# A change to a kernel

A Trainium2 kernel in Tile. Each change is traced through the code before it is run; then its result is given, and at the end why.

## The inputs

From the reference program:

~~~python
D_MODEL = 1024
BATCH = 1
SEQ = 512
DEPTH = 1
A_HEADS = 8
A_DK = 128
A_DV = D_MODEL // A_HEADS
A_QK = A_HEADS * A_DK
A_V = A_HEADS * A_DV
B_HEADS = 4
B_DK = (D_MODEL // 2) // B_HEADS
B_DV = D_MODEL // B_HEADS
B_QK = B_HEADS * B_DK
B_V = B_HEADS * B_DV
GLA_RANK = 16
GLA_TAU = 16.0
CHUNK = 64
N_EXPERTS = 32
TOP_K = 4
D_FF = D_MODEL
SWIGLU_LIMIT = 7.0
SWIGLU_ALPHA = 1.702
MOE_BLOCK = 128
PLE_DIM = 256
LN_EPS = 1e-5
RMS_EPS = 1e-6
DN_ALPHA = (2.0 * DEPTH) ** 0.25
DN_BETA = (8.0 * DEPTH) ** -0.25
IN_SIZES = (A_QK, A_QK, A_V, A_V, B_QK, B_QK, B_V, B_V, GLA_RANK, D_MODEL, D_MODEL)
D_IN = sum(IN_SIZES)
kernel_name = 'hybrid_hgrn2_gla_moe_block'
_first_inputs = setup_inputs
_narrow_inputs = setup_inputs
~~~

The reference program's inputs, by name, type and shape:

~~~text
x: float32 [1, 512, 1024]
p: float32 [1, 1, 512, 256]
emb_ln_g: float32 [1024]
emb_ln_b: float32 [1024]
hgrn_lb: float32 [2, 1024]
w_in: float32 [1, 1024, 9232]
w_gla_up: float32 [1, 16, 512]
b_gla_up: float32 [1, 512]
norm_a_g: float32 [1, 128]
norm_b_g: float32 [1, 256]
w_proj_a: float32 [1, 1024, 1024]
w_proj_b: float32 [1, 1024, 1024]
w_out: float32 [1, 1024, 1024]
ln_mix_g: float32 [1, 1024]
ln_mix_b: float32 [1, 1024]
w_router: float32 [1, 1024, 32]
b_router: float32 [1, 32]
w_gate_up: float32 [1, 32, 1024, 2048]
b_gate_up: float32 [1, 32, 2048]
w_down: float32 [1, 32, 1024, 1024]
b_down: float32 [1, 32, 1024]
w_ple_gate: float32 [1, 1024, 1024]
w_ple_proj: float32 [1, 256, 1024]
ln_moe_g: float32 [1, 1024]
ln_moe_b: float32 [1, 1024]
~~~

## The kernel

This version passes the check below. Parts that the changes do not touch are left out, as marked.

~~~python
import math
from contextlib import ExitStack, nullcontext
import concourse.bass as bass
import concourse.tile as tile
from concourse import mybir
from concourse._compat import with_exitstack
from concourse.masks import make_identity
F32 = mybir.dt.float32
F32R = mybir.dt.float32r
BF16 = mybir.dt.bfloat16
I32 = mybir.dt.int32
U32 = mybir.dt.uint32
# ... lines 13 to 16 left out
PSUM = bass.MemoryType.PSUM
DRAM = bass.MemoryType.DRAM
P = 128
S = 512
NT = S // P
D = 1024
KD = D // P
NE = 32
TOPK = 4
DFF = 1024
LIMIT = 7.0
SW_ALPHA = 1.702
LN_EPS = 1e-5
RMS_EPS = 1e-6
ALPHA = 2.0 ** 0.25
QSCALE = 128.0 ** -0.5
OFF_QA, OFF_FA, OFF_IA, OFF_GA = 0, 1024, 2048, 3072
OFF_QB, OFF_KB, OFF_VB, OFF_RB = 4096, 4608, 5120, 6144
# ... lines 35 to 43 stand in the diff
RING3 = 2
# ... lines 45 to 55 stand in the diff
AFTER = 2
# ... lines 57 to 70 stand in the diff
    v_, s_, g_, t_ = nc.vector, nc.scalar, nc.gpsimd, nc.tensor
    def col(vec, n):
        return vec.rearrange("(n p) -> p n", p=P)
    def rowb(vec):
        return vec.rearrange("(o d) -> o d", o=1).to_broadcast([P, vec.shape[0]])
    x = a["x"][0]
    w_in = a["w_in"][0]
    dram = ctx.enter_context(tc.tile_pool(name="dram", bufs=1, space=DRAM))
# ... lines 79 to 83 left out
    h2_d = dram.tile([S, D], F32, name="h2_d")
    y_d = dram.tile([S + P, D], F32, name="y_d")
    b_d = dram.tile([3 * NE, 3 * D], BF16, name="b_d")
    const = ctx.enter_context(tc.tile_pool(name="const", bufs=1, side="left"))
    split = ctx.enter_context(tc.tile_pool(name="split", bufs=3, side="left"))
    ring = ctx.enter_context(tc.tile_pool(name="ring", bufs=3, side="left"))
    vg_pool = ctx.enter_context(tc.tile_pool(name="vg", bufs=3, side="left"))
    hT = ctx.enter_context(tc.tile_pool(name="hT", bufs=4, side="left"))
    psm = ctx.enter_context(tc.tile_pool(name="psm", bufs=4, space=PSUM))
# ... lines 93 to 96 left out
    sp = start.enter_context(tc.tile_pool(name="start", bufs=2, side="right"))
# ... lines 98 to 100 left out
        xt = sp.tile([P, D], F32, name="xt", tag="xt", bufs=4)
# ... lines 102 to 110 left out
            raw = ring.tile([P, 4, 512], F32, name="raw", tag="raw")
# ... lines 112 to 116 left out
    ident = const.tile([P, P], F32, name="ident")
    make_identity(nc, ident)
    mhalf = const.tile([P, NT], F32, name="mhalf")
    v_.memset(mhalf, -0.5)
    ones_f = const.tile([P, P], F32, name="ones_f")
    v_.memset(ones_f, 1.0)
    def broadcast_row(dst, row):
        for i in range(2):
            pt = psm.tile([P, 512], F32, name="pbr", tag="att")
            t_.matmul(pt, ones_f[0:1, :], row[:, i * 512:(i + 1) * 512], start=True, stop=True)
            s_.activation(dst[:, i * 512:(i + 1) * 512], pt, AF.Copy)
    ahead = [SPLIT_AHEAD]
# ... lines 129 to 136 stand in the diff
        return hi, lo
    def mm3(items):
        for ps, (xh, xl), (wh, wl), start, stop, keep in items:
            for x, st in ((xl, start), (xh, False)):
                t_.matmul(ps, wh if keep else x, x if keep else wh, start=st, stop=False)
        for ps, (xh, xl), (wh, wl), start, stop, keep in items:
            t_.matmul(ps, wl if keep else xh, xh if keep else wl, start=False, stop=stop)
    def project(ps_pool, wap, ncols, act, mode, evac, raws=(), tiles=range(NT)):
        blocks = range(ncols // P) if mode == "T" else tiles
# ... lines 146 to 148 left out
        ps = [ps_pool.tile([P, 512], F32, name="proj", tag="proj", bufs=4) for _ in blocks]
# ... lines 150 to 153 left out
                raw = ring.tile([P, kper, ncols], F32, name="raw", tag="raw")
# ... lines 155 to 171 left out
    def row_stats(pool, src, m=P, keep=lambda ins: ins, bufs=1):
        st = pool.tile([m, 2, 6], F32, name="ln_st", tag="ln_st")
        for i in range(2):
            keep(v_.bn_stats(st[:, i, :], src[:, i * 512:(i + 1) * 512]))
        mv = pool.tile([m, 2], F32, name="ln_mv", tag="ln_mv", bufs=bufs)
        keep(v_.bn_aggr(mv, st))
        rs = pool.tile([m, 1], F32, name="ln_rs", tag="ln_rs", bufs=bufs)
        keep(v_.tensor_scalar(rs, mv[:, 1:2], LN_EPS, None, op0=ALU.add))
        g_.tensor_tensor(rs, rs, mhalf[:m, 0:1], op=ALU.pow)
        return mv[:, 0:1], rs
    def normed(dst, src, stats, gb, bb, keep=lambda ins: ins):
        mean, rs = stats
        keep(v_.scalar_tensor_tensor(dst, src, mean, gb, op0=ALU.subtract, op1=ALU.mult))
        keep(v_.scalar_tensor_tensor(dst, dst, rs, bb, op0=ALU.mult, op1=ALU.add))
    def layer_norm(pool, dst, src, gb, bb, m=P):
# ... lines 187 to 193 left out
        for half in range(2):
            pt = psm.tile([P, 4, P], F32, name="pt", tag="att")
# ... lines 196 to 207 left out
    att = ExitStack()
    ap_ = att.enter_context(tc.tile_pool(name="attn", bufs=2, side="right"))
# ... lines 210 to 216 left out
    g_.affine_select(cmask_f, ones_f, pattern=[[1, P]], base=0, channel_multiplier=-1,
                     compare_op=ALU.is_ge, fill=0.0)
# ... lines 219 to 260 left out
        first, last = bs[:, :, 0], bs[:, :, sub - 1]
        r2 = ap_.tile([P, ns], F32, name="r2", tag="r2")
        v_.tensor_tensor(r2, first, last, op=ALU.add)
# ... lines 264 to 268 left out
        s_.activation(qt, en, AF.Exp, scale=gs)
        s_.activation(en, en, AF.Exp, scale=-gs)
        v_.tensor_tensor(qt, qt, q, op=ALU.mult)
        v_.scalar_tensor_tensor(en, k, kmul, en, op0=ALU.mult, op1=ALU.mult)
# ... lines 273 to 303 left out
        for lv, half in enumerate((0, 1, 2, 4, 8, 16, 32, 64)):
# ... lines 305 to 383 left out
                po = psm.tile([P, 512], F32, name="po", tag="att")
# ... lines 385 to 404 left out
                pt = psm.tile([P, 512], F32, name="pt", tag="att")
# ... lines 406 to 439 left out
        bs, ks, qs, vg = {}, {}, {}, {}
# ... lines 441 to 458 left out
        st = {}
# ... lines 460 to 499 left out
        v_.tensor_reduce(fm, flags, axis=AX.X, op=ALU.max)
        v_.tensor_scalar(fm, fm, 1.0, None, op0=ALU.is_gt)
# ... lines 502 to 506 left out
    def join_a(oT):
        for c in range(2):
            gate = (gate_b, gt)[c]
            nc.sync.dma_start(gate, ga_d[4 * c:4 * c + 4].rearrange("i p t -> p i t"))
            def ev(i, ps):
                v_.tensor_tensor(gate[:, i, :], ps, gate[:, i, :], op=ALU.mult)
                if i % 2:
                    g_.dma_start(m1_d[4 * c + i - 1:4 * c + i + 1].rearrange("i p t -> p i t"), gate[:, i - 1:i + 1, :])
            project(psm, a["w_proj_a"][0][:, c * 512:(c + 1) * 512], 512, lambda k: oT[k], "T", ev)
# ... lines 516 to 523 stand in the diff
        v_.tensor_tensor(lrl[:, :, :16], lrw, f32(lrh[:, :, :16]), op=ALU.subtract)
        pl = psm.tile([P, 512], F32, name="pl", tag="proj", bufs=4)
        for k in range(KD):
            xh, xl = h_act(k)
            mm3([(pl, (xh, xl), (lrh[:, k, :], lrl[:, k, :]), k == 0, k == KD - 1, True)])
# ... lines 529 to 532 left out
        bs, ks, qs, vg = {}, {}, {}, {}
        for h in range(4):
            pg = psm.tile([P, 512], F32, name="pg", tag="att")
# ... lines 536 to 559 left out
        st = {}
# ... lines 561 to 610 left out
    last = part_a(None, oTa)
# ... lines 612 to 619 left out
        for u, dst in enumerate((vt, gt)):
# ... lines 621 to 623 left out
    with tc.If(wide[0] > 0):
        with tc.tile_pool(name="rob", bufs=1, side="right") as rp:
# ... lines 626 to 648 left out
    rtc = ctx.enter_context(tc.tile_pool(name="rtc", bufs=1, side="right"))
    ep = ctx.enter_context(tc.tile_pool(name="ep", bufs=1, side="right"))
    h2x = ExitStack()
    h2p = h2x.enter_context(tc.tile_pool(name="h2p", bufs=1, side="right"))
    K4 = NT * TOPK
    brt = rtc.tile([1, NE], F32, name="brt")
    wrw = h2p.tile([P, KD, NE], F32, name="wrw")
    iota_e = rtc.tile([P, NE], F32, name="iota_e")
    iota_s = rtc.tile([P, P], F32, name="iota_s")
    pcol = rtc.tile([P, 1], F32, name="pcol")
# ... lines 659 to 667 stand in the diff
    tixf = rtc.tile([P, NT, TOPK], F32, name="tixf")
    mask = rtc.tile([P, NT, NE], F32, name="mask")
    mask_b = rtc.tile([P, NT, NE], BF16, name="mask_b")
# ... lines 671 to 683 stand in the diff
        nc.gpsimd.dma_start(wrw, a["w_router"][0].rearrange("(k p) e -> p k e", p=P))
        nc.gpsimd.dma_start(brt, a["b_router"][0].rearrange("(o e) -> o e", o=1))
        g_.iota(iota_e, pattern=[[1, NE]], base=0, channel_multiplier=0, allow_small_or_imprecise_dtypes=True)
# ... lines 687 to 710 stand in the diff
            for n in range(NT):
                t_.matmul(pv[:, e, :], ohs[:, n, e, :], ids[:, n, :], start=(n == 0), stop=(n == NT - 1))
        tb = pool.tile([P, ne, 3], F32, name="tb", tag="tb")
# ... lines 714 to 729 stand in the diff
        v_.tensor_tensor(ws, ws, tw[:, :, 2], op=ALU.add)
    def tables(pool, e0, ne, base, gi, si, ws, places):
# ... lines 732 to 739 stand in the diff
    s_.activation(sig_cap, sig_cap, AF.Sigmoid, scale=SW_ALPHA)
    brows = ep.tile([P, 3 * D], BF16, name="brows")
    bhl, bdl = brows[:, :2 * DFF], brows[:, 2 * DFF:]
    sel = ep.tile([P, NE], BF16, name="sel")
    v_.memset(sel, 0.0)
# ... lines 745 to 750 left out
    gb2 = h2p.tile([P, 2, D], F32, name="gb2")
# ... lines 752 to 763 left out
    for c in range(2):
        def ev(i, ps):
# ... lines 766 to 768 left out
            hi = H1[c][:, i, :]
# ... lines 770 to 776 left out
    nc.gpsimd.dma_start(gb2[:, 1, :], rowb(a["ln_mix_b"][0]))
# ... lines 778 to 780 left out
    h2t = plx.enter_context(tc.tile_pool(name="h2t", bufs=1, side="left"))
    plp = plx.enter_context(tc.tile_pool(name="plp", bufs=1, side="left"))
# ... lines 783 to 797 stand in the diff
    ohs_f = ep.tile([P, K4 * NE + NT * M], F32, name="ohs_f", tag="xg")
    oh = ohs_f[:, :K4 * NE].rearrange("p (k e) -> p k e", e=NE)
    ohf = ohs_f[:, K4 * NE:].rearrange("p (n m) -> p n m", m=M)
# ... lines 801 to 804 left out
    ohs0 = rtc.tile([P, NT, 4, P], BF16, name="ohs", tag="ohs")
    lg = psm.tile([P, 4, P], F32, name="plg", tag="att")[:, :, :NE]
    ppv = psm.tile([P, 4, P], F32, name="ppos", tag="att")[:, :, :NE]
# ... lines 808 to 810 left out
        for half in range(2):
            pt = psm.tile([P, 4, P], F32, name="pt", tag="att")
# ... lines 813 to 841 left out
    def place(n, halves=(0, 1)):
# ... lines 843 to 850 left out
    def embed(i):
        n = i % NT
        cs = slice(i // NT * P, (i // NT + 1) * P)
        if n == 0:
            raw = emb["gate"] = plp.tile([P, KD, P], F32, name="rawg", tag="rawg")
            nc.scalar.dma_start(raw, a["w_ple_gate"][0][:, cs].rearrange("(k q) c -> q k c", q=P))
            rawp = emb["proj"] = plp.tile([P, 2, P], F32, name="rawp")
            nc.scalar.dma_start(rawp, a["w_ple_proj"][0][:, cs].rearrange("(k q) c -> q k c", q=P))
            emb["out"] = plp.tile([P, NT, P], F32, name="stg")
        t = slice(n * P, (n + 1) * P)
        pg = psm.tile([P, 512], F32, name="ple", tag="att")
        for k in range(KD):
            t_.matmul(pg[:, :P], H2[:, k, t], emb["gate"][:, k, :], start=(k == 0), stop=(k == KD - 1))
        for k in range(2):
            t_.matmul(pg[:, P:2 * P], pT[:, k, t], emb["proj"][:, k, :], start=(k == 0), stop=(k == 1))
        dst = emb["out"][:, n, :]
        s_.activation(dst, pg[:, :P], AF.Sigmoid)
        v_.tensor_tensor(dst, pg[:, P:2 * P], dst, op=ALU.mult)
        if n == NT - 1:
            nc.gpsimd.dma_start(y_d[:S, cs].rearrange("(n q) c -> q n c", q=P), emb["out"], accum_op=ALU.add)
# ... lines 871 to 873 left out
        items = []
# ... lines 875 to 882 left out
        return {n: psm.tile([P, 512], F32, name="proj", tag="proj", bufs=4) for n in tiles}
    def add_out(c, ps):
        cs = slice(c * 512, (c + 1) * 512)
# ... lines 886 to 888 left out
        held, ps = [], out_banks((0, 1))
# ... lines 890 to 894 left out
        pt = psm.tile([P, 512], F32, name="pt", tag="att")
# ... lines 896 to 901 left out
    ps = out_banks((2, 3))
# ... lines 903 to 908 left out
    ps = out_banks((2, 3))
    held = []
    for m in range(4):
        held.append(out_parts(0, m))
        if m == 0:
            out_sums(ps, 0, held[0], True, False)
    ahead[0] = 0
    for n in (2, 3):
# ... lines 917 to 930 stand in the diff
    place(0)
    second_norm(2)
    logits(2)
    second_norm(3)
    place(1, (0,))
    choose(2, 3)
    logits(3)
    place(1, (1,))
    place(2, (0,))
    chosen = choose(3, 4)
    place(2, (1,))
    low_after += [chosen] * 3
# ... lines 943 to 949 stand in the diff
        t2 = tmp.rearrange("p (e f) -> p e f", f=NE)
        v_.tensor_tensor(t2, key[:, None, :].to_broadcast([P, NE, NE]), key[:, :, None].to_broadcast([P, NE, NE]),
                         op=ALU.is_gt)
        v_.tensor_reduce(rank, t2, axis=AX.X, op=ALU.add)
        one = tmp[:, :NE]
        v_.tensor_tensor(one, rank, sel, op=ALU.mult)
        mine = rtc.tile([P, 1], F32, name="mine")
        v_.tensor_reduce(mine, one, axis=AX.X, op=ALU.add)
        v_.tensor_scalar(sel_by, ranks_c, mine, None, op0=ALU.is_equal)
# ... lines 959 to 967 left out
        v_.tensor_reduce(chosen_place, t3, axis=AX.X, op=ALU.add)
        v_.tensor_tensor(t3, oh, rank[:, None, :].to_broadcast([P, K4, NE]), op=ALU.mult)
        v_.tensor_reduce(chosen_rank, t3, axis=AX.X, op=ALU.add)
# ... lines 971 to 983 left out
    def first_tables():
        pc = psm.tile([P, 512], F32, name="pcnt", tag="att")
        for n in range(NT):
            t_.matmul(pc[:, :NE], ones_b, mask_b[:, n, :], start=(n == 0), stop=(n == NT - 1))
        with tc.issue_after(chosen):
            sort_experts(pc[:, :NE])
        cap = rtc.tile([P, NE], F32, name="cap")
        caps(cap)
        v_.tensor_tensor(cap, pc[:, :NE], cap, op=ALU.subtract)
        cm = rtc.tile([1, 1], F32, name="cm")
# ... lines 994 to 1010 stand in the diff
        v_.tensor_reduce(sm, ex, axis=AX.X, op=ALU.add)
# ... lines 1012 to 1025 stand in the diff
            s_.activation(tmp, hr[:, n, :], AF.Copy, scale=ALPHA)
            nc.scalar.dma_start(y_d[n * P:(n + 1) * P, :], tmp)
        nc.scalar.dma_start(y_d[S:], hr[:, 0, :])
    def more_experts(pool, ps_pool, e, gi_d, si_d, ws_d):
        de = bass.ds(e, 1)
        ge = pool.tile([P, 1], I32, name="ge")
# ... lines 1032 to 1035 left out
        xg = pool.tile([P, D], F32, name="xgo", tag="xgo")
        g_.indirect_dma_start(out=xg, out_offset=None, in_=h2_d,
                              in_offset=bass.IndirectOffsetOnAxis(ap=ge, axis=0))
        def turned(src):
            dst = pool.tile([P, KD, P], F32, name="turned", tag="turned")
            for half in range(2):
                pt = ps_pool.tile([P, 4, P], F32, name="pto", tag="att")
                for j in range(4):
                    k = half * 4 + j
                    t_.transpose(pt[:, j, :], src[:, k * P:(k + 1) * P], ident)
                v_.tensor_copy(dst[:, half * 4:half * 4 + 4, :], pt)
            return dst
        xT = turned(xg)
        pg = [ps_pool.tile([P, 512], F32, name=f"pgo{i}", tag="proj", bufs=4) for i in range(4)]
# ... lines 1050 to 1069 left out
        po = [ps_pool.tile([P, 512], F32, name=f"poo{i}", tag="att") for i in range(2)]
        for k in range(KD):
            raw = pool.tile([P, D], F32, name="wdo", bufs=2)
# ... lines 1073 to 1075 left out
        og = pool.tile([P, D], F32, name="ogo")
        bt = pool.tile([P, D], F32, name="bdo")
        nc.sync.dma_start(bt, a["b_down"][0][de, :].to_broadcast([P, D]))
        for j in range(2):
            c = slice(j * 512, (j + 1) * 512)
            v_.tensor_tensor(og[:, c], po[j], bt[:, c], op=ALU.add)
            s_.activation(og[:, c], og[:, c], AF.Copy, scale=we)
# ... lines 1083 to 1131 stand in the diff
        return fetched
    keep = tc.keep_in_program_order
    side = []
    def take_step():
        if side:
            side.pop(0)()
    def norm_steps():
        got = {}
        def first(n):
            mean, rs = got[n] = row_stats(ep, yts[n], keep=keep, bufs=NT + 1)
            if n in POOL_ROWS:
                g_.tensor_tensor(mean, mean, rs, op=ALU.mult)
                g_.tensor_scalar(mean, mean, -1.0, None, op0=ALU.mult)
        def second(n):
            if n in POOL_ROWS:
# ... lines 1147 to 1183 stand in the diff
        else:
            wg_e, wd_e = a["w_gate_up"][0][e:e + 1], a["w_down"][0][e:e + 1]
            pick = sel[:, e:e + 1]
# ... lines 1187 to 1189 left out
            return wd_e[:, 2 * u * P:(2 * u + 2) * P, :].rearrange("o (j p) d -> p (o j) d", j=2)
        if e == NE - 1:
            yr = rows_to_add_to(e)
# ... lines 1193 to 1295 stand in the diff
    plx.close()
    most = nc.values_load(over[0:1, 0:1], min_val=0, max_val=S)
    gi_d = dram.tile([NE, P], I32, name="gi_d")
# ... lines 1299 to 1306 stand in the diff
                             tixf.rearrange("p n k -> p (n k)")[:, :, None].to_broadcast([P, K4, NE]), op=ALU.is_equal)
            weight_parts(ohn)
            capn = oc.tile([P, NE], F32, name="capn")
            caps(capn)
            v_.tensor_tensor(pos1, pos1, capn[:, None, :].to_broadcast([P, NT, NE]), op=ALU.subtract)
        for blk in range((S - SHORT_CAP + P - 1) // P):
            base = blk * P
            with tc.If(most > base):
                with tc.tile_pool(name="ov", bufs=1, side="left") as op:
                    gi = op.tile([P, NE], I32, name="gio")
                    si = op.tile([P, NE], I32, name="sio")
                    ws = op.tile([P, NE], F32, name="wso")
                    for e0 in range(0, NE, 8):
                        es = slice(e0, e0 + 8)
# ... lines 1321 to 1325 left out
        with tc.tile_pool(name="fin", bufs=1, side="left") as fp:
            gb3 = fp.tile([P, D], F32, name="gb3")
            bb3 = fp.tile([P, D], F32, name="bb3")
# ... lines 1329 to 1353 left out
~~~

## The check

Each version is built for the chip and then run in the instruction-level simulator with its race detector on. The run must end, and the outputs must be finite and agree with the reference within bounds. A version can fail by a data race, a semaphore race, a deadlock, NaN or inf, wrong values, a read of memory that it has not written, or a refusal by the build. The simulator fills memory that was never written with NaN and refuses most reads of bytes that still belong to an earlier tile. Tile gives a tile its slot at its first write; tiles of one tag take their slots in the order in which the code first writes them, while other ready work may be reordered; a deadlock over slots is found when the kernel is built. The race detector takes semaphore waits and drains, with what follows from them, as order. Queue order serves between TensorE's matmuls and transposes, except in the row-tile case below; on another engine it does not order a compute instruction's write after an earlier compute instruction's read, whatever the distance. It also counts as data races, when nothing orders them, two engines on one PSUM bank and 32-partition quadrant, reads included; two matmuls from different row tiles of one tiling mode into one bank and quadrant; and two Pool instructions in which different Q7 cores both read or both write the same 16 partitions, the cores being counted from each operand's start partition. A wait on an engine's compute instruction covers its earlier compute instructions. Most reads of SBUF or PSUM bytes last written under another tensor's name are refused, padding included.

## Change 1, to the kernel above

~~~diff
--- before.py
+++ after.py
@@ -35,9 +35,11 @@
 OFF_LR, OFF_GTA, OFF_GTB = 7168, 7184, 8208
 RANGE_32 = 80.0
 RANGE_SUB = 140.0
+BLOCKS = ((0, 64), (64, 32))
 CAP = 96
 SHORT_CAP = 64
-SHORT = 12
+SHORT_AT = range(7, 32, 2)
+SHORT = len(SHORT_AT)
 FIXED = 2
 SPLIT_AHEAD = 300
 ORDER = "0gb1w2w3"
@@ -45,11 +47,8 @@
 FREE = 3
 LATE = 4
 TURN_AT = 3
-HALF_AT = 1
 TABLES_AT = 3
-TAB = 2
-LAST = 1
-NORM_AT = 17
+NORM_AT = 25
 STEPS = "0 142 5367"
 POOL_ROWS = (0, 1)
 FETCH_AT = 3
@@ -57,14 +56,14 @@
 def f32(ap):
     return ap.bitcast(F32)
 def order_of_ranks():
-    n = NE - FIXED - 1
-    short = [i * SHORT // n != (i + 1) * SHORT // n for i in range(n)]
-    longer, shorter = iter(range(FIXED, NE - 1 - SHORT)), iter(range(NE - 1 - SHORT, NE - 1))
-    ranks = list(range(FIXED)) + [next(shorter if b else longer) for b in short] + [NE - 1]
-    return ranks, [False] * FIXED + short + [False]
+    short = [e in SHORT_AT for e in range(NE)]
+    longer, shorter = iter(range(NE - SHORT)), iter(range(NE - SHORT, NE))
+    return [next(shorter if b else longer) for b in short], short
 RANKS, IS_SHORT = order_of_ranks()
-def slots(e):
-    return SHORT_CAP if IS_SHORT[e] else CAP
+def blocks(e):
+    return [(i, first, n, P // n) for i, (first, n) in enumerate(BLOCKS[:1] if IS_SHORT[e] else BLOCKS)]
+def by_parts(rows, n):
+    return rows.rearrange("s (j d) -> (s j) d", j=n)
 @with_exitstack
 def block_kernel(ctx: ExitStack, tc: tile.TileContext, a: dict, out: bass.AP):
     nc = tc.nc
@@ -129,8 +128,8 @@
     low_after = []
     def split_parts(src, shape, tag="w"):
         with tc.high_priority(offset=ahead[0]):
-            hi = split.tile(shape, F32R, name="hi_" + tag, tag="hi")
-            lo = split.tile(shape, F32R, name="lo_" + tag, tag="lo")
+            both = split.tile([P, 2] + shape[1:], F32R, name="parts_" + tag, tag="parts")
+            hi, lo = both[:, 0], both[:, 1]
             s_.activation(hi, src, AF.Copy)
             with tc.issue_after(low_after.pop()) if low_after else nullcontext():
                 v_.tensor_tensor(lo, src, f32(hi), op=ALU.subtract)
@@ -516,8 +515,8 @@
     def part_b(lmask, oT, lead):
         lrw = ap_.tile([P, KD, 16], F32, name="lrw", tag="lrw", bufs=1)
         nc.sync.dma_start(lrw, w_in[:, OFF_LR:OFF_LR + 16].rearrange("(k p) c -> p k c", p=P))
-        lrh = split.tile([P, KD, P], F32R, name="lrh", tag="hi")
-        lrl = split.tile([P, KD, P], F32R, name="lrl", tag="lo")
+        lrs = split.tile([P, 2, KD, P], F32R, name="lrs", tag="parts")
+        lrh, lrl = lrs[:, 0], lrs[:, 1]
         v_.memset(f32(lrh), 0.0)
         v_.memset(f32(lrl), 0.0)
         s_.activation(lrh[:, :, :16], lrw, AF.Copy)
@@ -659,9 +658,9 @@
     dump = rtc.tile([P, 1], F32, name="dump")
     ones_b = rtc.tile([P, P], BF16, name="ones_b")
     tri = rtc.tile([P, P], BF16, name="tri")
-    gidx = rtc.tile([P, NE], I32, name="gidx")
-    sidx = rtc.tile([P, NE], I32, name="sidx")
-    wslot = rtc.tile([P, NE], F32, name="wslot")
+    gidx = rtc.tile([P, NE, 2], I32, name="gidx")
+    sidx = rtc.tile([P, NE, 2], I32, name="sidx")
+    wslot = rtc.tile([P, NE, 2], F32, name="wslot")
     over = rtc.tile([1, 1], I32, name="over")
     top = rtc.tile([P, NT, 8], F32, name="top")
     tix = rtc.tile([P, NT, 8], U32, name="tix")
@@ -671,13 +670,15 @@
     pos1 = rtc.tile([P, NT, NE], F32, name="pos1")
     place1 = rtc.tile([P, NT, NE], F32, name="place1")
     ranks_c = rtc.tile([P, NE], F32, name="ranks_c")
+    slot_of = rtc.tile([P, 2, P], BF16, name="slot_of")
+    row_mul = rtc.tile([P, 4], F32, name="row_mul")
+    row_add = rtc.tile([P, 4], F32, name="row_add")
     key = rtc.tile([P, NE], F32, name="key")
     key_c = rtc.tile([P, NE], F32, name="key_c")
     rank = rtc.tile([P, NE], F32, name="rank")
     order = rtc.tile([1, NE], I32, name="order")
     ex = rtc.tile([P, NT, TOPK], F32, name="ex")
-    before = rtc.tile([P, NT, LAST], F32, name="before")
-    others = rtc.tile([P, NT, LAST], F32, name="others")
+    token1 = rtc.tile([P, NT], F32, name="token1")
     ids = rtc.tile([P, NT, 3], BF16, name="ids")
     wparts = rtc.tile([P, NT, NE, 3], BF16, name="wparts")
     def routing_setup():
@@ -687,24 +688,37 @@
         g_.iota(iota_s, pattern=[[1, P]], base=1, channel_multiplier=0, allow_small_or_imprecise_dtypes=True)
         g_.iota(pcol, pattern=[[0, 1]], base=0, channel_multiplier=1, allow_small_or_imprecise_dtypes=True)
         v_.tensor_scalar(dump, pcol, float(S), None, op0=ALU.add)
+        v_.memset(row_add, 0.0)
+        for i, first, n, parts in blocks(0):
+            for c in (i, i + 2):
+                v_.memset(row_mul[:, c:c + 1], float(parts))
+            for j in range(parts):
+                r = slice(j * n, j * n + n)
+                v_.tensor_copy(slot_of[:, i, r], iota_s[:, first:first + n])
+                for c in (i, i + 2):
+                    v_.memset(row_add[r, c:c + 1], float(j))
         for i, r in enumerate(RANKS):
             g_.memset(ranks_c[:, i:i + 1], float(r))
         v_.tensor_scalar(key_c, iota_e, -1.0, float(NE), op0=ALU.mult, op1=ALU.add)
         for i in range(FIXED):
             v_.memset(key_c[:, i:i + 1], float((FIXED + 1 - i) * 32 * (S + 1) * 2))
-        v_.memset(key_c[:, NE - 1:], -float(32 * (S + 1) * 2))
         v_.memset(ones_b, 1.0)
         v_.tensor_scalar(tri, iota_s, -1.0, pcol, op0=ALU.add, op1=ALU.is_gt)
         for n in range(NT):
             v_.memset(ids[:, n, 0:1], float(n * P))
-            v_.tensor_scalar(others[:, n, :], pcol.to_broadcast([P, LAST]), float(n * P + 1), None, op0=ALU.add)
+            v_.tensor_scalar(token1[:, n:n + 1], pcol, float(n * P + 1), None, op0=ALU.add)
             v_.tensor_copy(ids[:, n, 1:2], pcol)
         v_.memset(ids[:, :, 2:3], 1.0)
     def one_hot_slots(ohs, n, e0, ne, base, places):
         v_.scalar_tensor_tensor(
             ohs[:, n], places[:, n, e0:e0 + ne, None].to_broadcast([P, ne, P]), float(-base),
             iota_s[:, None, :].to_broadcast([P, ne, P]), op0=ALU.add, op1=ALU.is_equal)
-    def table_rows(pool, ohs, ne, gi, si):
+    def block_slots(ohs, e0):
+        for n in range(NT):
+            for j in range(2):
+                v_.tensor_tensor(ohs[:, n, 2 * j:2 * j + 2], place1[:, n, e0 + j:e0 + j + 1, None].to_broadcast([P, 2, P]),
+                                 slot_of, op=ALU.is_equal)
+    def table_rows(pool, ohs, ne, gi, si, parts):
         pt = psm.tile([P, 512], F32, name="ptab", tag="att")
         pv = pt[:, :ne * 3].rearrange("p (e c) -> p e c", c=3)
         for e in range(ne):
@@ -714,16 +728,20 @@
         v_.tensor_copy(tb.rearrange("p e c -> p (e c)"), pt[:, :ne * 3])
         ti = pool.tile([P, ne], F32, name="ti", tag="ti")
         v_.tensor_tensor(ti, tb[:, :, 0], tb[:, :, 1], op=ALU.add)
-        v_.tensor_copy(gi, ti)
         em = pool.tile([P, ne], F32, name="em", tag="em")
         v_.tensor_scalar(em, tb[:, :, 2], -1.0, 1.0, op0=ALU.mult, op1=ALU.add)
-        v_.scalar_tensor_tensor(si, em, dump, ti, op0=ALU.mult, op1=ALU.add)
-    def table_weights(pool, ohs, e0, ne, ws):
+        v_.scalar_tensor_tensor(em, em, dump, ti, op0=ALU.mult, op1=ALU.add)
+        for rows, dst in ((ti, gi), (em, si)):
+            if parts:
+                v_.tensor_tensor(rows, rows, row_mul, op=ALU.mult)
+                v_.tensor_tensor(rows, rows, row_add, op=ALU.add)
+            v_.tensor_copy(dst, rows)
+    def table_weights(pool, ohs, e0, ne, per, ws):
         pt = psm.tile([P, 512], F32, name="ptab", tag="att")
         pv = pt[:, :ne * 3].rearrange("p (e c) -> p e c", c=3)
         for e in range(ne):
             for n in range(NT):
-                t_.matmul(pv[:, e, :], ohs[:, n, e, :], wparts[:, n, e0 + e, :], start=(n == 0), stop=(n == NT - 1))
+                t_.matmul(pv[:, e, :], ohs[:, n, e, :], wparts[:, n, e0 + e // per, :], start=(n == 0), stop=(n == NT - 1))
         tw = pool.tile([P, ne, 3], F32, name="tw", tag="tw")
         v_.tensor_copy(tw.rearrange("p e c -> p (e c)"), pt[:, :ne * 3])
         v_.tensor_tensor(ws, tw[:, :, 0], tw[:, :, 1], op=ALU.add)
@@ -732,8 +750,10 @@
         ohs = pool.tile([P, NT, ne, P], BF16, name="ohs", tag="ohs")
         for n in range(NT):
             one_hot_slots(ohs, n, e0, ne, base, places)
-        table_rows(pool, ohs, ne, gi, si)
-        table_weights(pool, ohs, e0, ne, ws)
+        table_rows(pool, ohs, ne, gi, si, False)
+        table_weights(pool, ohs, e0, ne, 1, ws)
+    def pair(t, e0):
+        return t[:, e0:e0 + 2, :].rearrange("p e i -> p (e i)")
     M = CAP
     sig_cap = ep.tile([P, 1], F32, name="sig_cap")
     v_.memset(sig_cap, LIMIT)
@@ -783,15 +803,7 @@
     moe2 = ExitStack()
     ring3 = moe2.enter_context(tc.tile_pool(name="ring3", bufs=RING3, side="right"))
     shp = moe2.enter_context(tc.tile_pool(name="shp", bufs=1, side="right"))
-    picks = [shp.tile([P, 2, SHORT_CAP], BF16, name=f"pick{i}") for i in range(2)]
-    for t in picks:
-        v_.memset(t, 0.0)
-    shift = shp.tile([P, P], F32R, name="shift")
-    v_.memset(f32(shift), 0.0)
-    v_.tensor_copy(shift[SHORT_CAP:, :SHORT_CAP], ident[SHORT_CAP:, SHORT_CAP:])
-    lows = [shp.tile([P, 512], F32R, name=f"lows{i}") for i in range(2)]
-    for t in lows:
-        v_.memset(f32(t[:SHORT_CAP, :]), 0.0)
+    xs, as_ = [shp.tile([P, KD, CAP], F32, name=f"turned{i}") for i in range(2)]
     pT = plp.tile([P, 2, S], F32, name="pT")
     ptile = ep.tile([P, NT, 256], F32, name="ptile", tag="xg")
     nc.gpsimd.dma_start(ptile, a["p"][0, 0].rearrange("(n q) d -> q n d", q=P))
@@ -917,14 +929,10 @@
         for m in range(1, 4):
             out_sums({n: ps[n]}, m, held[m], False, m == 3)
         add_out(0, {n: ps[n]})
-    xt, at = [hT.tile([P, 2, KD, M], F32R, name=f"turned{i}", tag="A") for i in range(2)]
-    for t in (xt, at):
-        g_.tensor_copy(t[:, 0, 0, :1], ones_f[:, :1])
     px = [psm.tile([P, 4, P], F32, name="px", tag="proj", bufs=4) for _ in range(2)]
-    zeros_b = rtc.tile([1, 512], BF16, name="zeros_b")
-    v_.memset(zeros_b, 0.0)
     def frame(half, start):
-        t_.matmul(px[half].rearrange("p k m -> p (k m)"), ones_b[0:1, :], zeros_b, start=start, stop=not start)
+        nothing, one = sel[0:1, 1:2].to_broadcast([1, P]), ones_b[0:1, 0:1].to_broadcast([1, 512])
+        t_.matmul(px[half].rearrange("p k m -> p (k m)"), nothing, one, start=start, stop=not start)
     frame(0, True)
     frame(1, True)
     choose(0, 2)
@@ -943,7 +951,6 @@
     for half in range(2):
         place(3, (half,))
         frame(half, False)
-    v_.tensor_copy(before, ppv[:, :, NE - LAST:])
     def sort_experts(pc):
         tmp = ep.tile([P, D], F32, name="tmp", tag="og")
         v_.scalar_tensor_tensor(key, pc, 32.0, key_c, op0=ALU.mult, op1=ALU.add)
@@ -994,17 +1001,8 @@
         v_.tensor_reduce(cm, cap[0:1, :], axis=AX.X, op=ALU.max)
         v_.tensor_scalar(cm, cm, 0.0, None, op0=ALU.max)
         v_.tensor_copy(over, cm)
-        le = slice(NE - LAST, NE)
-        cnt = rtc.tile([P, LAST], F32, name="cnt")
-        v_.tensor_copy(cnt, pc[:, le])
-        v_.tensor_tensor(others, others, before, op=ALU.subtract)
-        v_.tensor_tensor(others, others, cnt[:, None, :].to_broadcast([P, NT, LAST]), op=ALU.add)
-        v_.tensor_tensor(before, mask[:, :, le], others, op=ALU.mult)
-        v_.tensor_tensor(others, others, before, op=ALU.subtract)
-        v_.tensor_tensor(place1[:, :, le], place1[:, :, le], others, op=ALU.add)
-        for n in range(NT):
-            one_hot_slots(ohs0, n, 0, 4, 0, place1)
-        table_rows(rtc, ohs0, 4, gidx[:, :4], sidx[:, :4])
+        block_slots(ohs0, 0)
+        table_rows(rtc, ohs0, 4, pair(gidx, 0), pair(sidx, 0), True)
         v_.tensor_tensor(ex, top[:, :, :TOPK], top[:, :, 0:1].to_broadcast([P, NT, TOPK]), op=ALU.subtract)
         s_.activation(ex, ex, AF.Exp)
         sm = rtc.tile([P, NT], F32, name="sm")
@@ -1012,14 +1010,35 @@
         v_.reciprocal(sm, sm)
         v_.tensor_tensor(ex, ex, sm[:, :, None].to_broadcast([P, NT, TOPK]), op=ALU.mult)
         weight_parts(oh)
-        table_weights(rtc, ohs0, 0, 4, wslot[:, :4])
+        table_weights(rtc, ohs0, 0, 4, 2, pair(wslot, 0))
     def caps(dst):
-        v_.tensor_scalar(dst, rank, float(NE - 1 - SHORT), float(SHORT_CAP - CAP), op0=ALU.is_ge, op1=ALU.mult)
+        v_.tensor_scalar(dst, rank, float(NE - SHORT), float(SHORT_CAP - CAP), op0=ALU.is_ge, op1=ALU.mult)
         v_.tensor_scalar(dst, dst, float(CAP), None, op0=ALU.add)
-        v_.memset(dst[:, NE - 1:], float(CAP))
     def main_tables(e0):
-        es = slice(e0, e0 + 4)
-        tables(rtc, e0, 4, 0, gidx[:, es], sidx[:, es], wslot[:, es], place1)
+        ohs = rtc.tile([P, NT, 4, P], BF16, name="ohs", tag="ohs")
+        block_slots(ohs, e0)
+        table_rows(rtc, ohs, 4, pair(gidx, e0), pair(sidx, e0), True)
+        table_weights(rtc, ohs, e0, 4, 2, pair(wslot, e0))
+    def fill_last():
+        mine = rtc.tile([P, NT], F32, name="mine_f", tag="tw")
+        mine_b = rtc.tile([P, NT], BF16, name="mine_b")
+        place = place1[:, :, NE - 1]
+        v_.tensor_scalar(mine, place, 0.0, None, op0=ALU.is_gt)
+        v_.tensor_copy(mine_b, mine)
+        pm = psm.tile([P, 512], F32, name="plast", tag="att")
+        for n in range(NT):
+            for i in range(n):
+                t_.matmul(pm[:, n:n + 1], ones_b, mine_b[:, i:i + 1], start=(i == 0), stop=False)
+            t_.matmul(pm[:, n:n + 1], tri, mine_b[:, n:n + 1], start=(n == 0), stop=True)
+        for n in range(NT):
+            t_.matmul(pm[:, NT:NT + 1], ones_b, mine_b[:, n:n + 1], start=(n == 0), stop=(n == NT - 1))
+        counts = rtc.tile([P, NT + 1], F32, name="counts", tag="tb")
+        v_.tensor_copy(counts, pm[:, :NT + 1])
+        v_.tensor_tensor(token1, token1, counts[:, :NT], op=ALU.subtract)
+        v_.tensor_scalar(token1, token1, counts[:, NT:], None, op0=ALU.add)
+        v_.tensor_scalar(mine, mine, -1.0, 1.0, op0=ALU.mult, op1=ALU.add)
+        v_.tensor_tensor(token1, token1, mine, op=ALU.mult)
+        v_.tensor_tensor(place, place, token1, op=ALU.add)
     def scaled_rows():
         for n in range(NT):
             tmp = ep.tile([P, D], F32, name="tmp", tag="og")
@@ -1083,49 +1102,42 @@
         g_.indirect_dma_start(out=y_d, out_offset=bass.IndirectOffsetOnAxis(ap=se, axis=0), in_=og,
                               in_offset=None, compute_op=ALU.add)
     units = [vg_pool] * 2 + [ring3] * RING3 + [vg_pool] + [ring] * 3
-    units += [hT] * 2 + [gb2.rearrange("p j d -> p (j d)")]
+    units += [split] * 3 + [hT] * 4 + [gb2.rearrange("p j d -> p (j d)")]
     units += [hr[:, 2 * i:2 * i + 2, :].rearrange("p j d -> p (j d)") for i in range(2)]
     ctr = [0]
     def unit(src):
         u = units[ctr[0] % len(units)]
         ctr[0] += 1
-        if u in (vg_pool, ring, ring3, hT):
-            raw = u.tile(list(src.shape), F32, name="raw", tag="A" if u is hT else "raw")
+        if u in (vg_pool, ring, ring3, hT, split):
+            raw = u.tile(list(src.shape), F32, name="raw", tag={hT: "A", split: "parts"}.get(u, "raw"))
         else:
             raw = u if len(src.shape) == 2 else u.rearrange("p (j d) -> p j d", j=src.shape[1])
         load = nc.sync.dma_start(raw, src)
         if FREE <= ctr[0] <= len(units):
             tc.keep_in_program_order(load)
         return raw
-    def halve(pt, th, tl, m, half):
-        ks = slice(half * 4, half * 4 + 4)
-        s_.activation(th[:, ks, :m], pt[:, :, :m], AF.Copy)
-        v_.tensor_tensor(tl[:, ks, :m], pt[:, :, :m], f32(th[:, ks, :m]), op=ALU.subtract)
-    def transposed(src, th, tl, m, half):
+    def gather(e):
+        xg = ep.tile([P, D // 2 + D // 4], F32, name="xg", tag="xg")
+        for i, first, n, parts in blocks(e):
+            g_.indirect_dma_start(out=columns_of(xg, i), out_offset=None, in_=by_parts(h2_d, parts),
+                                  in_offset=bass.IndirectOffsetOnAxis(ap=gidx[:, e, i:i + 1], axis=0))
+        return xg
+    def columns_of(t, i):
+        return t[:, :D // 2] if i == 0 else t[:, D // 2:]
+    def turned(src, dst, block, cs):
+        i, first, n, parts = block
         pt = psm.tile([P, 4, P], F32, name="ptr", tag="att")
-        for j in range(4):
-            t_.transpose(pt[:, j, :m], src[:, j * P:(j + 1) * P], ident[:m, :m])
-        halve(pt, th, tl, m, half)
-    def gather(e):
-        m = slots(e)
-        xg = ep.tile([m, D], F32, name="xg", tag="xg")
-        g_.indirect_dma_start(out=xg, out_offset=None, in_=h2_d,
-                              in_offset=bass.IndirectOffsetOnAxis(ap=gidx[:m, e:e + 1], axis=0))
-        return xg
-    def parts_of(t, e):
-        if not IS_SHORT[e]:
-            return t[:, 0], t[:, 1]
-        both = side_by_side(t)
-        return both[:, :, 0, :], both[:, :, 1, :]
-    def side_by_side(t):
-        flat = t.rearrange("p a k m -> p (a k m)")[:, :KD * 2 * SHORT_CAP]
-        return flat.rearrange("p (k a m) -> p k a m", k=KD, a=2)
+        for j, c in enumerate(cs):
+            t_.transpose(pt[:, j, :], columns_of(src, i)[:, c * P:(c + 1) * P], ident)
+        s_.activation(dst[:, :, first:first + n].rearrange("p (j c) t -> p c j t", j=parts)[:, cs[0]:cs[-1] + 1],
+                      pt[:, :len(cs), :].rearrange("p c (j t) -> p c j t", j=parts), AF.Copy)
     def turn_tokens(xg, e):
-        for half in range(2):
-            transposed(xg[:, half * 512:(half + 1) * 512], *parts_of(xt, e), slots(e), half)
+        for block in blocks(e):
+            turned(xg, xs, block, range(KD // block[3]))
     def spread(dst, vec):
-        nc.sync.dma_start(bb3[0:1, :], vec.rearrange("(o d) -> o d", o=1))
-        broadcast_row(dst, bb3[0:1, :])
+        row = lasts["bias"][0:1, :]
+        nc.sync.dma_start(row, vec.rearrange("(o d) -> o d", o=1))
+        broadcast_row(dst, row)
     def fetch_rows():
         for n in range(NT):
             fetched = nc.sync.dma_start(yts[n], y_d[n * P:(n + 1) * P, :])
@@ -1147,37 +1159,63 @@
                 shift, rs = got[n]
                 keep(s_.activation(yts[n], yts[n], AF.Identity, scale=rs, bias=shift))
                 g_.tensor_tensor(yts[n], yts[n], gb3, op=ALU.mult)
-                g_.tensor_tensor(yts[n], yts[n], bb3, op=ALU.add)
+                g_.tensor_tensor(yts[n], yts[n], lasts["bias"], op=ALU.add)
             else:
-                normed(yts[n], yts[n], got[n], gb3, bb3, keep)
+                normed(yts[n], yts[n], got[n], gb3, lasts["bias"], keep)
             nc.sync.dma_start(out[n * P:(n + 1) * P, :], yts[n])
         def wait():
             pass
         side.extend([wait] * NORM_AT)
         for c in STEPS:
             side.append(wait if c == " " else lambda c=c: (first if c < "4" else second)(int(c) % 4))
-    def rows_of(e):
-        return bass.IndirectOffsetOnAxis(ap=sidx[:M, e:e + 1], axis=0)
+    def rows_of(e, i):
+        return bass.IndirectOffsetOnAxis(ap=sidx[:, e, i:i + 1], axis=0)
     def rows_to_add_to(e):
-        yr = ep.tile([M, D], F32, name="yr", tag="xg")
-        g_.indirect_dma_start(out=yr, out_offset=None, in_=y_d, in_offset=rows_of(e))
+        yr = ep.tile([P, D // 2], F32, name="yr", tag="xg")
+        g_.indirect_dma_start(out=yr, out_offset=None, in_=by_parts(y_d, 2), in_offset=rows_of(e, 0))
         return yr
-    def last_rows(e, po, yr):
+    def half_rows(dst, src):
         for j in range(2):
-            c = slice(j * 512, (j + 1) * 512)
-            keep(v_.scalar_tensor_tensor(yr[:, c], po[j][:M, :], wslot[:M, e:e + 1], yr[:, c], op0=ALU.mult, op1=ALU.add))
-        stats = row_stats(ep, yr, M, keep, NT + 1)
+            r = slice(j * SHORT_CAP, (j + 1) * SHORT_CAP)
+            s_.activation(dst[r, :], src[r, j * 512:(j + 1) * 512], AF.Copy)
+    def last_rows(e, po, yr, gain2, bias2):
+        keep(v_.scalar_tensor_tensor(yr, po, wslot[:, e, 0:1], yr, op0=ALU.mult, op1=ALU.add))
+        st = ep.tile([P, 6], F32, name="last_st")
+        mv = ep.tile([P, 2], F32, name="last_mv")
+        keep(v_.bn_stats(st, yr))
+        keep(v_.bn_aggr(mv, st))
+        pb = psm.tile([P, 512], F32, name="pboth", tag="att")[:, :2]
+        t_.matmul(pb, mean_of_two, mv, start=True, stop=True)
+        mr = ep.tile([P, 2], F32, name="last_mr")
+        keep(v_.tensor_tensor(mv[:, 0:1], mv[:, 0:1], pb[:, 0:1], op=ALU.subtract))
+        keep(v_.tensor_tensor(mv[:, 0:1], mv[:, 0:1], mv[:, 0:1], op=ALU.mult))
+        keep(v_.scalar_tensor_tensor(mr[:, 1:2], mv[:, 0:1], LN_EPS, pb[:, 1:2], op0=ALU.add, op1=ALU.add))
+        keep(v_.tensor_copy(mr[:, 0:1], pb[:, 0:1]))
+        g_.tensor_tensor(mr[:, 1:2], mr[:, 1:2], mhalf[:, 0:1], op=ALU.pow)
         while side:
             take_step()
-        normed(yr, yr, stats, gb3[:M], bb3[:M], keep)
-        g_.indirect_dma_start(out=out, out_offset=rows_of(e), in_=yr, in_offset=None)
+        normed(yr, yr, (mr[:, 0:1], mr[:, 1:2]), gain2, bias2, keep)
+        g_.indirect_dma_start(out=by_parts(out, 2), out_offset=rows_of(e, 0), in_=yr, in_offset=None)
     yts = [H2[:, 2 * n:2 * n + 2, :].rearrange("p k t -> p (k t)") for n in range(NT)]
     gb3 = pT.rearrange("p k t -> p (k t)")
-    bb3 = plp.tile([P, D], F32, name="bb3", tag="rawg")
+    lasts = {}
     done = []
+    def embeds(e):
+        while len(done) < min(e + 1 + (e >= NE - 7) + (e >= NE - 5), NE):
+            embed(len(done))
+            done.append(e)
+    def products(block, ps, x, w, start=False, stop=False, cs=None, closed=False):
+        i, first, n, parts = block
+        for j in range(parts):
+            cols = w.rearrange("p m (j c) -> p m j c", j=parts)[:, :, j, :]
+            m, c = cols.shape[1:]
+            dst = ps[j * n:(j + 1) * n, :m * c].rearrange("p (m c) -> p m c", m=m)
+            if cs is not None:
+                dst, cols = dst[:, :, cs], cols[:, :, cs]
+            t_.matmul(dst, x, cols, start=start, stop=stop, skip_group_check=closed)
     def expert(e):
-        m, short = slots(e), IS_SHORT[e]
-        if RANKS[e] != e or FIXED <= e < NE - 1:
+        short = IS_SHORT[e]
+        if e >= FIXED:
             number = nc.values_load(order[0:1, e:e + 1], engines=[mybir.EngineType.SP], min_val=0, max_val=NE - 1)
             wg_e, wd_e = a["w_gate_up"][0][bass.ds(number, 1)], a["w_down"][0][bass.ds(number, 1)]
             pick = sel_by[:, e:e + 1]
@@ -1193,103 +1231,123 @@
             fetched = fetch_rows()
             norm_steps()
         xg = gather(e + 1) if 0 < e < NE - 1 else None
-        if short:
-            picked = picks[e % 2]
-            s_.activation(picked[:, 0, :], pick.to_broadcast([P, SHORT_CAP]), AF.Copy)
-            pick = picked.rearrange("p a m -> p (a m)")
-        else:
-            pick = pick.to_broadcast([P, m])
-        rows = P if short else m
-        def biases(ps, src):
-            for i, t in enumerate(ps):
-                t_.matmul(t[:rows, :], pick, src[:, i * 512:(i + 1) * 512], start=True, stop=False)
-        pg = [psm.tile([P, 512], F32, name="pg", tag="proj", bufs=4) for i in range(4)]
-        biases(pg, bhl)
-        sgs = rtc.tile([m, 2, 512], F32, name="sgs", tag="ohs")
-        def activate(j):
-            sg, up = sgs[:, j, :], ep.tile([m, 512], F32, name="up", tag="up")
-            s_.activation(sg, pg[j][:m, :], AF.Sigmoid, scale=SW_ALPHA)
-            v_.tensor_scalar(up, pg[2 + j][:m, :], LIMIT + 1.0, 1.0 - LIMIT, op0=ALU.min, op1=ALU.max)
-            v_.scalar_tensor_tensor(sg, sg, sig_cap[:m], up, op0=ALU.min, op1=ALU.mult)
-            v_.scalar_tensor_tensor(sg, pg[j][:m, :], LIMIT, sg, op0=ALU.min, op1=ALU.mult)
-        def halves(wh, wl, j):
-            return wh[:, j * 512:(j + 1) * 512], wl[:, j * 512:(j + 1) * 512]
-        def products(t, k, items, last):
-            if short:
-                both = side_by_side(t)[:, k].rearrange("p a m -> p (a m)")
-                for part in range(2):
-                    for ps, w in items:
-                        t_.matmul(ps, both, w[part], start=False, stop=last and part == 1)
-            else:
-                mm3([(ps[:m, :], (t[:, 0, k, :m], t[:, 1, k, :m]), w, False, last, False) for ps, w in items])
-        def join(ps):
-            if short:
-                for t, low in zip(ps, lows):
-                    s_.activation(low[SHORT_CAP:, :], t[SHORT_CAP:, :], AF.Copy)
-                    t_.matmul(t, shift, low, start=False, stop=True, skip_group_check=True)
+        first, *more = blocks(e)
+        bias_up = bhl.rearrange("p (m c) -> p m c", m=2)
+        bias_down = bdl.rearrange("p (m c) -> p m c", m=1)
+        def tokens(t, k, block):
+            return t[:, k, block[1]:block[1] + block[2]]
+        def up(k, raw, **how):
+            w = raw.rearrange("p (m c) -> p m c", m=2)
+            for i in range(2):
+                products(first, pg[i], tokens(xs, k, first), w[:, i:i + 1], **how)
+                take_step()
+        def up_more(k, raw, **how):
+            for block in more:
+                products(block, pq, tokens(xs, k, block), raw.rearrange("p (m c) -> p m c", m=2), **how)
+        pg = [psm.tile([P, 512], F32, name="pg", tag="proj", bufs=4) for i in range(2)]
+        for i in range(2):
+            products(first, pg[i], pick.to_broadcast([P, first[2]]), bias_up[:, i:i + 1], True)
+        for block in more:
+            pq = psm.tile([P, 512], F32, name="pq", tag="proj", bufs=4)
+            products(block, pq, pick.to_broadcast([P, block[2]]), bias_up, True)
+        sgs = rtc.tile([P, D // 2 + D // 4], F32, name="sgs", tag="ohs")
+        def activate(gate, up, dst, n):
+            tmp = ep.tile([P, n], F32, name="up", tag="up")
+            s_.activation(dst, gate, AF.Sigmoid, scale=SW_ALPHA)
+            v_.tensor_scalar(tmp, up, LIMIT + 1.0, 1.0 - LIMIT, op0=ALU.min, op1=ALU.max)
+            v_.scalar_tensor_tensor(dst, dst, sig_cap, tmp, op0=ALU.min, op1=ALU.mult)
+            v_.scalar_tensor_tensor(dst, gate, LIMIT, dst, op0=ALU.min, op1=ALU.mult)
         late = []
         for k in range(KD):
             if e == 0 and k == TABLES_AT:
                 first_tables()
                 xg = gather(1)
+                main_tables(2)
             raw = unit(rows_up(k))
+            late.append((k, raw))
             if k < KD - LATE:
-                for h in range(2):
-                    wh, wl = split_parts(raw[:, h * D:(h + 1) * D], [P, D])
-                    products(xt, k, [(pg[2 * h + j], halves(wh, wl, j)) for j in range(2)], False)
-                    take_step()
-            else:
-                late.append((k, raw))
-        for j in range(2):
+                up(k, raw)
+                if k % 2:
+                    for old in late:
+                        up_more(*old)
+                    late = []
+        if short:
+            for h in range(2):
+                cs = slice(h * 256, (h + 1) * 256)
+                for k, raw in late:
+                    up(k, raw, cs=cs, stop=k == KD - 1, closed=h == 1)
+                activate(pg[0][:, cs], pg[1][:, cs], sgs[:, cs], 256)
+            turned(sgs, as_, first, range(2))
+        else:
             for k, raw in late:
-                wh, wl = split_parts(raw.rearrange("p (h j c) -> p h j c", h=2, j=2)[:, :, j, :], [P, 2, 512])
-                products(xt, k, [(pg[2 * h + j], (wh[:, h, :], wl[:, h, :])) for h in range(2)], k == KD - 1)
-                take_step()
-            join([pg[j], pg[2 + j]])
-            activate(j)
-            if j == 0:
-                transposed(sgs[:, 0, :], *parts_of(at, e), m, 0)
+                up(k, raw, stop=k == KD - 1)
+            activate(pg[0], pg[1], sgs[:, :512], 512)
+            for k, raw in late:
+                up_more(k, raw, stop=k == KD - 1)
+            activate(pq[:, :256], pq[:, 256:], sgs[:, 512:], 256)
+            turned(sgs, as_, first, range(4))
         if e == NE - 2:
+            lasts["bias"] = plp.tile([P, D], F32, name="bb3", tag="rawg")
+            lasts["gain2"] = plp.tile([P, NT, P], F32, name="stg").rearrange("p n c -> p (n c)")
             spread(gb3, a["ln_moe_g"][0])
+            half_rows(lasts["gain2"], gb3)
         if e == NE - 1:
-            spread(bb3, a["ln_moe_b"][0])
+            spread(lasts["bias"], a["ln_moe_b"][0])
         while len(done) < min(e + 1 + (e >= NE - 7) + (e >= NE - 5), NE):
             embed(len(done))
             done.append(e)
-        po = [psm.tile([P, 512], F32, name="po", tag="att") for i in range(2)]
-        biases(po, bdl)
-        for u in range(4):
-            if e == NE - 1 and u >= FETCH_AT:
+        po = psm.tile([P, 512], F32, name="po", tag="att")
+        products(first, po, pick.to_broadcast([P, first[2]]), bias_down, True)
+        for block in more:
+            turned(sgs, as_, block, range(2))
+            pq = psm.tile([P, 512], F32, name="pq", tag="att")
+            products(block, pq, pick.to_broadcast([P, block[2]]), bias_down, True)
+        todo = []
+        for i, u in enumerate((0, 2, 1, 3) if short else range(4)):
+            if e == NE - 1 and i >= FETCH_AT:
                 with tc.issue_after(fetched.ins):
                     raw = unit(rows_down(u))
             else:
                 raw = unit(rows_down(u))
-            if u == HALF_AT:
-                transposed(sgs[:, 1, :], *parts_of(at, e), m, 1)
-            if u == TURN_AT and xg is not None:
+            if short and i == 1:
+                turned(sgs, as_, first, range(2, 4))
+            if i == TURN_AT and xg is not None:
                 turn_tokens(xg, e + 1)
             for h in range(2):
-                k = 2 * u + h
-                wh, wl = split_parts(raw[:, h, :], [P, D])
-                products(at, k, [(po[j], halves(wh, wl, j)) for j in range(2)], k == KD - 1)
+                products(first, po, tokens(as_, 2 * u + h, first), raw[:, h:h + 1, :], stop=i == 3 and h == 1)
                 take_step()
-        join(po)
-        og = ep.tile([m, D], F32, name="og", tag="og")
-        for j in range(2):
-            s_.activation(og[:, j * 512:(j + 1) * 512], po[j][:m, :], AF.Copy, scale=wslot[:m, e:e + 1])
+                todo.append((2 * u + h, raw[:, h:h + 1, :]))
+            if i % 2:
+                for block in more:
+                    for k, w in todo:
+                        products(block, pq, tokens(as_, k, block), w, stop=k == KD - 1)
+                todo = []
+        og = ep.tile([P, D // 2 + D // 4], F32, name="og", tag="og")
+        for i, _, n, parts in blocks(e):
+            s_.activation(columns_of(og, i), (po, pq)[i][:, :D // parts] if i else po, AF.Copy, scale=wslot[:, e, i:i + 1])
         if e == NE - 1:
+            bias2 = xs.rearrange("p k t -> p (k t)")[:, :D // 2]
+            half_rows(bias2, lasts["bias"])
             while len(side) > AFTER:
                 take_step()
-            last_rows(e, po, yr)
+            last_rows(e, po, yr, lasts["gain2"], bias2)
             return og
-        g_.indirect_dma_start(out=y_d, out_offset=bass.IndirectOffsetOnAxis(ap=sidx[:m, e:e + 1], axis=0),
-                              in_=og, in_offset=None, compute_op=ALU.add)
+        for i, _, n, parts in blocks(e):
+            g_.indirect_dma_start(out=by_parts(y_d, parts), out_offset=rows_of(e, i), in_=columns_of(og, i), in_offset=None,
+                                  compute_op=ALU.add)
+    mean_of_two = shp.tile([P, P], F32, name="mean_of_two")
+    for j in range(2):
+        for i in range(2):
+            r, c = (slice(x * SHORT_CAP, (x + 1) * SHORT_CAP) for x in (j, i))
+            g_.tensor_scalar(mean_of_two[r, c], ident[r, r], 0.5, None, op0=ALU.mult)
     for half in range(2):
-        halve(px[half], xt[:, 0], xt[:, 1], M, half)
+        s_.activation(xs[:, half * 4:half * 4 + 4, :], px[half][:, :, :M], AF.Copy)
     scaled_rows()
     for e in range(NE):
-        if e % 4 == TAB and e + 4 - TAB < NE:
-            main_tables(e + 4 - TAB)
+        if e % 2 == 0 and 0 < e < NE - 2:
+            if e == NE - 4:
+                fill_last()
+            main_tables(e + 2)
         og = expert(e)
     moe2.close()
     h2x.close()
@@ -1299,8 +1357,8 @@
     si_d = dram.tile([NE, P], I32, name="si_d")
     ws_d = dram.tile([NE, P], F32, name="ws_d")
     with tc.If(most > 0):
-        g_.indirect_dma_start(out=y_d, out_offset=bass.IndirectOffsetOnAxis(ap=sidx[:M, NE - 1:NE], axis=0),
-                              in_=og, in_offset=None, compute_op=ALU.add)
+        g_.indirect_dma_start(out=by_parts(y_d, 2), out_offset=bass.IndirectOffsetOnAxis(ap=sidx[:, NE - 1, 0:1], axis=0),
+                              in_=og[:, :D // 2], in_offset=None, compute_op=ALU.add)
         with tc.tile_pool(name="ovc", bufs=1, side="left") as oc:
             ohn = oc.tile([P, K4, NE], F32, name="ohn")
             v_.tensor_tensor(ohn, iota_e[:, None, :].to_broadcast([P, K4, NE]),
~~~

### Trace

1. The diff by hunk.
- Constants: `BLOCKS = ((0, 64), (64, 32))`, 13 short ranks, `NORM_AT = 25`.
- `blocks`, `by_parts` replace `slots`.
- `split_parts`, `lrs`: one `[P, 2, ...]` tile, tag "parts", for tags "hi" and "lo".
- Tables: `gidx`, `sidx`, `wslot` become `[P, NE, 2]`; `slot_of`, `row_mul`, `row_add`, `token1` are new.
- `shp`: `xs`, `as_` for `picks`, `shift`, `lows`.
- `frame`: operands become broadcasts of `sel` and `ones_b`.
- `first_tables`, `main_tables`, `fill_last`: two slot blocks per expert; fillers for slot 31.
- `units`: three `split` and four `hT` slots.
- `turned`, `products`, `expert`: FP32 products on column tiles of 64 or 32 partitions.
- `last_rows`: half rows, `mean_of_two`.
- The overflow branch adds half rows.

2. Ranks. `range(7, 32, 2)` has 13 members, so `longer` yields 19 ranks, 0..18, and `shorter` yields 19..31. Positions 0 and 1 keep ranks 0 and 1, matching the FIXED keys. Position 31 takes rank 31. `caps` gives 64 exactly when `rank >= NE - SHORT` = 19, consistent with `IS_SHORT`. Position 31 now goes through `order` and `sel_by`, since `e >= FIXED`.

3. Splitting tile. `[P, 2] + shape[1:]` at D = 1024 holds 8 KiB; three are 24 KiB, as three hi plus three lo of 4 KiB were. `lrs` is also 2·8·128·4 = 8 KiB. Both halves are written before their reads.

4. Row indices. `slot_of[:, 0]` is 1..64 twice and `slot_of[:, 1]` is 65..96 four times; each fills 128 columns. `pair` yields columns (e0,0),(e0,0 block 1),(e0+1,0),(e0+1, block 1), so multipliers 2,4,2,4 in `row_mul` fit. `row_add` slices start at partitions 0, 32, 64, 96, within their quadrants. Can an index leave its tensor? The dump row is at most 639: 639·2+1 = 1279 < 1280 and 639·4+3 = 2559 < 2560. An empty slot gathers row `j` of `h2_d`, in range. Dump rows differ by partition, so no accumulating scatter names a row twice. Weights use `e0 + e // per`, with per = 2: right.

5. Does `frame` still add zero? `sel` is zeroed, then set in left-out lines; partition 0 serves expert 0 if rows are grouped by expert or by part, so `sel[0, 1]` should be 0. `ones_b` is written in `routing_setup`. The opening K=1 product has M = 128 and N = 512, so it covers the whole bank.

6. Layout of the turn. For block 0, row (j,t) of `xg` carries columns j·512 + c·128 + p. `turned` puts them at `k = j*4 + c`, through `"p (j c) t -> p c j t"`. Block 1 has four parts of 256, `range(2)`, k = j·2 + c. All 128 rows of each gather are written, so the full transpose reads nothing unwritten; short experts touch only columns 0..511.

7. `products`. A long expert: j = 0, 1 write partitions 0–63 and 64–127 of `pg[i]`; block 1 writes four 32-partition quadrants of `pq`. All have K = 128, one row tile, and differ only in column tile. Does one `start=True` erase another part? The Trainium skill's PSUM page makes the cleared region the bank times the quadrants written, and the parts occupy different quadrants. The moving operand is at most 512 columns, `[P, 2, 256]` for `pq`. Biases open each group; later products have start False.

8. Loop over k. Long: k = 0,1 then `up_more(0)`, `up_more(1)`; the same for 2,3; 4..7 stay in `late`, with stop at 7. Short: `late` holds 4..7; half h = 0 stops on columns 0..255, h = 1 passes `skip_group_check`. `activate` on h = 0 and the matmuls of h = 1 share a bank across engines; Tile's bank tracking serialises them. Down, short: order 0,2,1,3 needs k = 0,1,4,5 then 2,3,6,7; `turned(..., range(2))` supplies the first four, and `range(2, 4)` the rest before `u = 1`, at i = 1. At i = 1, u = 2 needs only 4,5. Good.

9. Slots. "att" has four banks: `po`, long `pq`, plus one transient turn. "proj" has four: `pg` two, `pq` one. "ohs" has one slot: `ohs0`, `ohs` of `main_tables(2)` inside k = 3, then `sgs`, whose first write comes in `activate`, later. "xg": `oh` is last used in `weight_parts(oh)`, before `gather(1)`. `main_tables(4)` precedes expert 2, and expert 3 gathers 4. At e = 28 tables 30 and 31 follow `fill_last`. No cycle.

10. Units: 2+2+1+3+3+4+1+2 = 18. A split slot holds 8 KiB, as a `[P, 2048]` unit needs. The old code already cycled all four `hT` slots between `xt`, `at` and two units, so all are free by then. Splits end before expert 0.

11. `fill_last`. `tri` counts earlier partitions, `ones_b` earlier tiles. For n = 0 the group is the single `tri` product with start; for n = 3, three `ones_b` products and then `tri`. Groups in bank `pm` follow one another; finished columns are not accumulated again, so cleared bits do no harm. Fillers get total + running number, so 64 slots hold distinct real tokens; their weights are 0. Tags "tw" and "tb" are released before `main_tables(30)` rewrites them.

12. Last expert. Steps: 8 in k < 4, 16 in the late halves, 8 in down, 32 in all; `side` holds 25 + 10 = 35. First norm work falls after `spread(lasts["bias"], ...)`. `AFTER` = 2 leaves two for `last_rows`. Embeds total 32 at e = 29, so "rawg", "stg" and `pT` are free at e = 30. `mean_of_two` has 0.5 at equal row mod 64; variance = mean of variances + squared half difference, which `mr` forms. Each VectorE instruction has one PSUM input at most. `bias2` reuses `xs` after its last read, all partitions written.

13. Pool: does `g_.tensor_scalar` with `r` = 64..127 let core 0 read what core 4 wrote in `ident`? `make_identity` lies far earlier; Pool must since have waited on results built from transposes with `ident`, or Tile's dependence supplies the wait. The four writes cover disjoint bytes.

14. Space. `shp` grows from 5120 to 6656 bytes; `rtc` gains roughly 950 and loses `zeros_b`, 1024. The total cannot be formed.

15. No fault was found. The riskiest new access is the half-bank stop and resume in `pg` for short experts; `closed=h == 1` and bank tracking cover it. Forecast: the version should pass, with left-out names and space as residual risk.

Verdict before the run: it passes the check (chance of passing: 72 in 100).

### Result

The version passed the check. It also gave the right result on a Trainium2 chip.

## Why change 1 passed

A near version read memory that it had not written, or went out of bounds:

~~~text
RuntimeError: Attempt to read data for sbuf tensor bb3_16975 (id: 1789) accessed memory that's potentially conflicting with
  - rawg_16316 (line 867, id: 1733)
~~~

From that version to this one:

~~~diff
--- before.py
+++ after.py
@@ -49,5 +49,5 @@
 TURN_AT = 3
 TABLES_AT = 3
-NORM_AT = 17
+NORM_AT = 25
 STEPS = "0 142 5367"
 POOL_ROWS = (0, 1)
~~~

The riskiest read is that of `lasts["bias"]` by the interleaved norm steps. `lasts["bias"]` takes the "rawg" slot in expert 30, where `spread(gb3, ...)` writes only its row 0. The other partitions get their bytes in expert 31, by `spread(lasts["bias"], a["ln_moe_b"][0])`.

`take_step()` runs before that spread 8 times for k below 4 and 16 times over the two halves of `late`, 24 in all. In `STEPS` the first entry that reads the bias is "4", the fourth. With `NORM_AT = 25` it is the 29th step, among the 8 of the down products, after the spread.

The near version keeps 17. There "4" is the 21st step and "5" the 24th, both before the spread. Each includes a Pool add of `lasts["bias"]`, at that point holding one written row over an old "rawg" tile. The message names `bb3` against `rawg` but no instruction; step "4" is the likely reader. The kernel before the change was safe with 17: its late loop took 8 steps, so 16 preceded the spread.

The order of the Python lines, from the code, decides this: Tile cannot make a read depend on a write traced later. The refusal of another tile's bytes is the checker's rule, shown by the message.

The trace in hindsight. The forecast was right. One remark in step 4 is false, without harm: the 64-row slices of `row_add`, at partitions 0 and 64, each span two quadrants and so do not stay "within their quadrants". Step 12 decided it: "8 in k < 4, 16 in the late halves, 8 in down" recounts to 24 before the spread and 32 in all, and 25 waits put the first norm work at step 26. It did not say that row 0 alone of the bias is written in expert 30, nor which entries read it, and step 15 ranked the half-bank resume in `pg` higher. Step 5 leaned on left-out writes of `sel`, step 13 on a presumed wait for `ident`, step 14 on a total that cannot be formed; the pass settles these three for this build.

To carry over. When a change alters how often a loop pops interleaved steps, recount the pops before each buffer's filling line and compare with the first queued step that reads it. A tile whose row 0 alone is written early already holds its slot, so its remaining partitions may still carry the earlier tile's bytes.
